# A change to a kernel

A Trainium2 kernel in raw Bass. Each change is traced through the code before it is run; then its result is given, and at the end why.

## The inputs

From the reference program:

~~~python
D_MODEL = 1024
BATCH = 1
SEQ = 512
DEPTH = 1
CHUNK = 64
N_ATTN_HEADS = 8
HEAD_DIM = 64
ATTN_WIDTH = N_ATTN_HEADS * HEAD_DIM
CONV_GROUPS = 8
CONV_WIDTH_CH = 512
CONV_K = 3
Q_BLOCK = 128
FFN_HIDDEN = int(math.ceil(8 * D_MODEL / 3 / 256) * 256)
RMS_EPS = 1e-6
_COLS = [ATTN_WIDTH, ATTN_WIDTH, ATTN_WIDTH, N_ATTN_HEADS,
         CONV_WIDTH_CH, CONV_WIDTH_CH, CONV_WIDTH_CH,
         D_MODEL, D_MODEL]
IN_COLS = sum(_COLS)
_SPLITS = list(np.cumsum(_COLS)[:-1])
N_MIXERS = 2
EXPAND = 2
BRANCH = EXPAND * D_MODEL
EPS = 1e-6
DA_HEAD = 64
DA_HEADS = BRANCH // (2 * DA_HEAD)
DA_VDIM = 2 * DA_HEAD
S5_GROUP = 16
S5_GROUPS = BRANCH // S5_GROUP
S5_STATE = 64
S5_CHUNK = 128
DT_MIN = 1e-3
DT_MAX = 1e-1
_drawn_inputs = setup_inputs
def setup_inputs(seed=0):
    out = dict(first_inputs(seed))
    for name, value in second_inputs(seed + 1).items():
        if name != "x":
            out[name + "_2"] = value
    return out
def setup_inputs(seed=0):
    import zlib
    import numpy as np
    out = dict(_drawn_inputs(seed))
    spreads = {}
    factors = {'l0_norm_g_2': 5.251,
     'l0_q_norm_g_2': 8.0,
     'l0_k_norm_g_2': 8.0,
     'l0_lam_q1_2': 8.0,
     'l0_lam_k1_2': 8.0,
     'l0_lam_q2_2': 38.344,
     'l0_lam_k2_2': 30.376,
     'l0_head_norm_g_2': 25.613}
    for name, (base, spread) in spreads.items():
        noise = np.random.default_rng([zlib.crc32(name.encode()), seed]).standard_normal(out[name].shape)
        drawn = base * np.exp(spread * noise) if base else spread * noise
        out[name] = __import__('jax').numpy.asarray(drawn.astype(out[name].dtype))
    for name, factor in factors.items():
        out[name] = (out[name] * factor).astype(out[name].dtype)
    return out
~~~

## The kernel

This version passes the check below. Parts that the changes do not touch are left out, as marked.

~~~python
from contextlib import ExitStack
import concourse.bass as bass
from concourse import mybir
F32 = mybir.dt.float32
F32R = mybir.dt.float32r
ACT = mybir.ActivationFunctionType
ALU = mybir.AluOpType
AX_X = mybir.AxisListType.X
P = 128
S = 512
D = 1024
TB = S // P
KD = D // P
FF = 2816
KF = FF // P
E2 = 2048
EPS = 1e-6
MASKED = -1e37
H1 = 8
H2 = 16
LAM0 = 0.2
QSEG = [0, 128, 384, 768]
KSEG = [0, 512, 896, 1152]
CAUSAL = 1280
C_Q, C_K, C_V, C_F, C_GB, C_GC, C_HC, C_SC, C_SA = 0, 512, 1024, 1536, 1544, 2056, 2568, 3080, 4104
PJ, SB, TBK = [0, 1, 2, 3], [4, 5], [6, 7]
HI4 = SB + TBK
PROJECTIONS = {"v", "qk", "cv", "gt", "br", "wo", "bo", "gu", "gp", "dn", "pj", "w2"}
BLOCKS = ["B11", "T3", "B21", "T2", "T1", "T4", "B22"]
BANKS = [0, 1, 0, 2, 3, 4, 3]
SUMS = ["T3", "T2", "T1", "T4"]
RING = [2, 3, 6, 7, 0, 1, 4, 5]
LASTJ = 10
class Once:
    def __init__(self, e):
        self.e, self.seen = e, {}
    def wait_ge(self, sem, value):
        if value > self.seen.get(sem.name, 0):
            self.seen[sem.name] = value
            self.e.wait_ge(sem, value)
class Half:
    def __init__(self, nk, nc, parts, special=None):
        self.nk, self.nc, self.parts, self.special = nk, nc, parts, special
        self.step = max(1, 512 // nc)
        self.pool = False
        self.pre = None
        self.cut = 0
        self.done = 0
        self.slot = None
        self.behind = None
        self.last = None
def row_bc(ap, n):
    return ap.rearrange("(a d) -> a d", a=1).to_broadcast([P, n])
def kview(w, k0, nk, c0, ncols):
    return w.rearrange("(k p) n -> p k n", p=P)[:, k0:k0 + nk, c0:c0 + ncols]
def flat(t):
    return t.rearrange("p a b -> p (a b)")
# ... lines 58 to 84 left out
        self.mix = len(self.h)
# ... lines 86 to 95 left out
        self.at = len(self.h)
# ... lines 97 to 107 left out
        last = len(self.h) - 1
# ... lines 109 to 125 left out
    def add(self, nk, nc, parts, special=None):
        self.h.append(Half(nk, nc, parts, special))
        return len(self.h) - 1
    def boundary(self, n, special_b, special_c):
        h = self.h
        h[n - 1].special, h[n].special = special_b, special_c
        for i, pre in enumerate(([n - 3, n - 1], [n - 2, n], [n + 1], [], [n + 2], [])):
            h[n - 4 + i].pre = pre
        h[n + 1].pool = h[n + 2].pool = True
class Order:
# ... lines 136 to 140 left out
        self.at, self.mm, n = {}, {}, {}
# ... lines 142 to 158 left out
    def put(self, *step):
        self.steps.append(step)
    def split(self, n, upto):
        if n >= len(self.W.h):
            return
        h = self.W.h[n]
        while h.cut < min(upto, h.nk):
            if h.cut == 0 and h.special is None:
                h.slot = len(self.owners) % 2
                h.behind = self.owners[-2] if len(self.owners) >= 2 else None
                self.owners.append(n)
            self.put("split", n, h.cut // h.step)
            h.cut = min(h.cut + h.step, h.nk)
    def unit(self, n, total, nkt, *name):
        h = self.W.h[n]
        for i0 in range(0, nkt, 2):
            self.put(*name, i0)
            h.last = (*name, i0)
            h.done += min(2, nkt - i0)
            for p in h.pre:
                if p < len(self.W.h):
                    self.split(p, -(-4 * self.W.h[p].nk * h.done // (3 * total)))
            if i0 + 2 < nkt:
                yield
    def finish(self, gen):
        for _ in gen:
            pass
    def advance(self, gen, n):
        for _ in range(n):
            next(gen, None)
    def merge(self, a, na, b, nb):
        live, due = True, 0
        for _ in a:
            due += nb
            while live and due >= na:
                due -= na
                live = next(b, b) is not b
        self.finish(b)
    def bank(self):
        self.turns += 1
        return self.spare[self.turns % len(self.spare)]
    def whole(self):
        W, put, finish, advance, merge = self.W, self.put, self.finish, self.advance, self.merge
# ... lines 202 to 227 left out
        finish(kproj)
        put("gains1")
        put("pad")
        merge(self.conv_and_gates(), 60, self.attn1(), 8 * 10 + 11)
        self.spare.pop()
        for j in range(4):
            for i in range(2):
# ... lines 235 to 283 left out
    def qk(self, which):
        for a in range(2):
            for j in range(4):
                yield from self.unit(2 + 2 * which + a, 16, 4, "qk", which, a, j)
                if a == 1:
                    self.put("qko", which, j)
                yield
    def conv_and_gates(self):
        n = self.W.cv
        for j in range(4):
            for a in range(2):
                for i in range(3):
                    yield from self.unit(n, 12, 4, "cv", j, a, i)
                    if a == 1:
                        self.put("cvo", j, i)
                    yield
                n += 1
        for i, m in ((0, 0), (0, 1), (1, 0)):
            yield from self.gate(0, i, m)
    def gate(self, j, i, m):
        yield from self.unit(self.W.gt + 3 * j + i, 16, 8, "gt", j, i, m)
        self.put("th", j, i, m)
        yield
    def attn1(self):
        self.put("rb", 0, self.bank())
        for h in range(H1 + 1):
            now, last = h < H1, h >= 1
            if not now:
                for _ in range(3):
                    yield
            for qb in range(TB):
                if now:
                    self.put("sc", h, qb, self.bank())
                    if qb:
                        self.put("dv", h, qb - 1)
                    yield
                for kb in ((), (0, 1), (2, 3), ())[qb]:
                    if last:
                        self.put("tu", h - 1, kb, self.bank())
                        yield
            if h + 1 < H1:
                self.put("rb", h + 1, self.bank())
                yield
            if last:
                self.put("pv", h - 1, self.bank())
            if now:
                self.put("dv", h, 3)
            yield
    def block_end(self, blk, nA, after, ahead):
        put = self.put
        put("bsq", blk)
        for tb in range(3):
            put("xr", blk, tb)
        put("tg", blk)
        for step in range(TB + 2):
            if step < TB:
                self.finish(self.unit(nA, 16, 4, "bo", blk, 0, step))
            else:
                self.advance(after, ahead[step - TB])
            if step == 1:
                put("xr", blk, 3)
            if step >= 2:
                put("ht", blk + 1, step - 2)
            if step < TB:
                self.finish(self.unit(nA + 1, 16, 4, "bo", blk, 1, step))
                put("ch", blk, step)
            if step == TB - 1:
                put("xn", blk)
# ... lines 352 to 410 left out
    def gate2(self):
        if self.og_wait:
            self.put("ga", self.og_wait.pop(), self.bank())
    def slot(self, h):
        put = self.put
        now, last, out = h < H2, 1 <= h <= H2, 2 <= h
# ... lines 417 to 455 left out
    def slots(self, a, b):
        for h in range(a, b):
            yield from self.slot(h)
    def w2_units(self, c, k, tbs=range(TB)):
        for tb in tbs:
            yield from self.unit(self.W.w2[c, k], 16, 4, "w2", c, k, tb)
            if k == 3:
                self.put("yo", c, tb)
            yield
    def w2_first(self):
        for k in range(3):
            yield from self.w2_units(0, k)
def build(nc, A, out, x1_d, x2_d, ot_d):
# ... lines 469 to 473 left out
    W = Weights(A, ot_v)
    H = W.h
    order = Order(W)
    STEPS, MM = order.steps, order.mm
    with ExitStack() as ctx:
        def sbuf(stack, name, shape, dt=F32):
            return stack.enter_context(nc.sbuf_tensor(name, shape, dt))
        def both(stack, name, shape):
            with ExitStack() as c:
                plain = sbuf(c, f"{name}_f", shape)
            return plain, sbuf(stack, name, shape, F32R)
        def sem(name):
            return ctx.enter_context(nc.semaphore(name))
        ps = [ctx.enter_context(nc.psum_tensor(f"ps{i}", [P, 512], F32)) for i in range(8)]
        ident = sbuf(ctx, "ident", [P, P])
# ... lines 489 to 499 left out
        mix = ExitStack()
        gpost = sbuf(mix, "gpost", [P, D])
        gpre = sbuf(mix, "gpre", [P, D])
        qh, ql, kh, kl = (sbuf(mix, n, [P, 4, S], F32R) for n in ("qh", "ql", "kh", "kl"))
        vh, vl = (sbuf(mix, n, [P, TB, 512], F32R) for n in ("vh", "vl"))
        yah, yal = (sbuf(mix, n, [P, 4, S], F32R) for n in ("yah", "yal"))
        sx = [sbuf(mix, f"sx{i}", [P, CAUSAL]) for i in range(2)]
        bt = [sbuf(mix, f"bt{i}", [P, CAUSAL]) for i in range(2)]
        pth_f, pth = both(mix, "pth", [P, CAUSAL])
        ptl_f, ptl = both(mix, "ptl", [P, CAUSAL])
        ctb_f, ctb = both(mix, "ctb", [P, 2 * S])
        cth, ctl = ctb[0:H1, 0:S], ctb[0:H1, S:2 * S]
        id8 = sbuf(mix, "id8", [H1, H1], F32R)
        cwt = sbuf(mix, "cwt", [P, 4, 3])
        bfb = sbuf(mix, "bfb", [P, H1])
        fx, fe, logf, cq = (sbuf(mix, n, [P, 32]) for n in ("fx", "fe", "logf", "cq"))
        nm, ls, rl = (sbuf(mix, n, [P, 8]) for n in ("nm", "ls", "rl"))
# ... lines 517 to 532 left out
        sl_f, sl = [t[0] for t in sl], [t[1] for t in sl]
# ... lines 534 to 572 left out
        QK_USED = lambda g: 16 * g + 16
# ... lines 574 to 578 left out
        def wide(n):
            h = H[n]
            return special[h.special] if h.special else (whi[h.slot][:, :], wlo[h.slot][:, :])
        def chunk(n, c):
            h = H[n]
            return slice(c * h.step * h.nc, min((c + 1) * h.step, h.nk) * h.nc)
        HTH, HTL = (lambda k: hth[:, k, :]), (lambda k: htl[:, k, :])
        YAH, YAL = (lambda k: yah[:, k, :]), (lambda k: yal[:, k, :])
        YBH, YBL = (lambda k: qh[:, k, :]), (lambda k: ql[:, k, :])
        MGH = lambda k: (kh if k < 4 else vh)[:, k % 4, :]
        MGL = lambda k: (kl if k < 4 else vl)[:, k % 4, :]
        GUH, GUL = (lambda k: guh[:, k, :]), (lambda k: gul[:, k, :])
        def OTH(k):
            return (hth[:, k, :] if k < 8 else qkh[0][:, k - 8, :] if k < 12 else
                    (x12[0][0][:], x12[0][1][:], qkh[1][:, 0, :], qkh[1][:, 1, :])[k - 12])
        def OTL(k):
            return (htl[:, k, :] if k < 8 else qkl[0][:, k - 8, :] if k < 12 else
                    (x12[1][0][:], x12[1][1][:], qkl[1][:, 0, :], qkl[1][:, 1, :])[k - 12])
# ... lines 597 to 601 left out
        gpre_in, gpost_in, small_in, y_out = sem("gpre_in"), sem("gpost_in"), sem("small_in"), sem("y_out")
        xo_in = [sem(f"xo_in{i}") for i in range(4)]
        ot_out = [sem(f"ot_out{i}") for i in range(2)]
        const, ident_made, tab_made, utri_made, tab0_made, ones_made = (
            sem(n) for n in ("const", "ident_made", "tab_made", "utri_made", "tab0_made", "ones_made"))
        warm_a, sq0, var0, pow0, xn0 = (sem(n) for n in ("warm_a", "sq0", "var0", "pow0", "xn0"))
        ht_pe, ht_hi, ht_lo = sem("ht_pe"), sem("ht_hi"), sem("ht_lo")
        v_hi, v_lo, qk_hi, qk_lo = (sem(n) for n in ("v_hi", "v_lo", "qk_hi", "qk_lo"))
        wf_hi, wf_lo, id8_made, fm_pe, ft_a, ft_pe = (sem(n) for n in ("wf_hi", "wf_lo", "id8_made", "fm_pe", "ft_a", "ft_pe"))
# ... lines 611 to 613 left out
        rb_pe, bias_d, sc_pe, max_d, exp_a, rec_d, pn_a, tu_pe, pt_hi, pt_lo, pv_pe, yb_hi, yb_lo = (
            sem(n) for n in ("rb_pe", "bias_d", "sc_pe", "max_d", "exp_a", "rec_d", "pn_a", "tu_pe", "pt_hi", "pt_lo",
                             "pv_pe", "yb_hi", "yb_lo"))
# ... lines 617 to 628 left out
        ss_pe, hvar_d, hpow_p, og_p, to_pe, ot_d2, ot_hi, ot_lo, yo_d = (
            sem(n) for n in ("ss_pe", "hvar_d", "hpow_p", "og_p", "to_pe", "ot_d2", "ot_hi", "ot_lo", "yo_d"))
        SMALL = 16 * 14
        HT = lambda blk, tb: 8 * blk + 2 * tb + 2
        HT_ALL = lambda blk: 8 * blk + 8
        MG_ALL = 8
        SPLITS = [16, 18, 0, 2, 4, 6, 8, 10, 12, 14, 20]
        GU = lambda k: SPLITS.index(k - k % 2) + 1
        BLOCK = lambda j, p: 7 * (j - 1) + p
        COMB = lambda j, i: 7 * (j - 1) + i
        U2, U3, C22, C21, GU1, C12, GU0 = range(1, 8)
        PRODUCT = lambda j, p: MM["gp", j, p, 3]
        BANK = lambda j, p: RING[(5 * (j - 1) + BANKS[p]) % 8]
# ... lines 642 to 649 left out
        S_LO = [None, 1, None, 2, 3, None, 4]
        def slot_of(j, p):
            s = (first_slot + BLOCK(j, p)) % 4
            cs = slice(1024 * (s % 2), 1024 * (s % 2) + 1024)
            return whi[s // 2][:, cs], wlo[s // 2][:, cs]
        def b_block(j, name):
            n = W.mix + 2 * j + int(name[1]) - 1
            c = 256 * (int(name[2]) - 1)
            return raw[n % 3][:, :].rearrange("p (k n) -> p k n", n=512)[:, :, c:c + 256]
        def t_place(j, name):
            return ts[(4 * (j - 1) + SUMS.index(name)) % 3][:, :, :]
        def block_of(j, p):
            return (b_block if BLOCKS[p][0] == "B" else t_place)(j, BLOCKS[p])
        four = lambda ap: ap.rearrange("p (k n) -> p k n", n=256)
        pair = lambda ap: ap.rearrange("p (k n) -> p k n", n=256)
        MIX_DONE = H[W.mix - 1].done
        DN_DONE = H[W.dn + 11].done
# ... lines 667 to 681 left out
        BO = lambda blk, tb: MM["bo", blk, 1, tb, 2]
        BSQ = lambda blk, tb, i: 12 * blk + (tb + 1 if i == 0 else 4 + 2 * tb + i)
        BVAR = lambda blk, tb, i: 12 * blk + 3 * tb + i
        BPOW = lambda blk, tb, i: 8 * blk + 2 * tb + i
        TG = lambda blk, tb, i: 8 * blk + 2 * tb + 1 + i
        XN = lambda blk, tb: 4 * blk + tb + 1
        RES = lambda blk, tb: 4 * blk + tb + 1
        block = ctx.enter_context(nc.Block())
        @block.tensor
        def _(e):
            pe = Once(e)
            free = {}
            def claim(b):
                for s, v in free.pop(b, ()):
                    pe.wait_ge(s, v)
# ... lines 697 to 716 left out
            EVERY = slice(0, S)
            for s in STEPS:
# ... lines 719 to 774 left out
                elif kind == "cum":
                    pe.wait_ge(f_d, 2)
                    pe.wait_ge(utri_made, 2)
                    for tb in range(TB):
                        m = e.matmul(ps[TBK[1]][0:H1, P * tb:S], logf[:, 8 * tb:8 * tb + 8], utri[:, 0:S - P * tb],
# ... lines 780 to 795 left out
                elif kind == "rb":
                    h, b = a
                    claim(b)
                    pe.wait_ge(ct_lo, 1)
                    pe.wait_ge(id8_made, 1)
                    l8 = id8[:, h:h + 1].to_broadcast([H1, P])
                    e.matmul(ps[b][:, :], l8, cth, start=True, stop=False)
                    e.matmul(ps[b][:, :], l8, ctl, start=False, stop=True).then_inc(rb_pe, 1)
                    free[b] = [(bias_d, 4 * h + 4)]
                elif kind == "sc":
                    h, qb, b = a
                    j, r, n = h // 2, slice(64 * (h % 2), 64 * (h % 2) + 64), P * (qb + 1)
                    qs, o = slice(P * qb, n), ps[b][:, 0:n]
                    claim(b)
                    pe.wait_ge(qk_lo, 4 + j + 1)
                    e.matmul(o, qh[r, j, qs], kh[r, j, 0:n], start=True, stop=False)
                    e.matmul(o, qh[r, j, qs], kl[r, j, 0:n], start=False, stop=False)
                    e.matmul(o, ql[r, j, qs], kh[r, j, 0:n], start=False, stop=True).then_inc(sc_pe, 1)
                    free[b] = [(max_d, 4 * h + qb + 1)]
                elif kind == "tu":
                    h, kb, b = a
                    claim(b)
                    for qb in range(kb, TB):
                        pe.wait_ge(pn_a, 4 * h + qb + 1)
                        m = e.transpose(ps[b][:, P * (qb - kb):P * (qb - kb) + P],
                                        sx[h % 2][:, QSEG[qb] + P * kb:QSEG[qb] + P * kb + P], ident[:])
                    m.then_inc(tu_pe, 1)
                    free[b] = [(pt_lo, 4 * h + kb + 1)]
                elif kind == "pv":
# ... lines 825 to 844 left out
                elif kind == "br":
                    j, m2, i, i0 = a
                    b = (SB, TBK)[i][m2]
                    if i0 == 0:
# ... lines 849 to 851 left out
                        else:
                            pe.wait_ge(yb_lo, H1)
                    three(W.gt + 3 * j + 2, ps[b][:, :], P * m2, False, (YAH, YBH)[i], (YAL, YBL)[i], 0, EVERY, True,
                          True, range(4 * i, 4 * i + 4), i0).then_inc(mm, 1)
                    free[b] = [(mg_d, 3 * (2 * j + m2) + 1 + i)]
                elif kind == "wo":
# ... lines 858 to 865 left out
                elif kind == "bo":
                    blk, i, tb, i0 = a
                    E = ends[blk]
# ... lines 869 to 871 left out
                    three(E["nA"] + i, ps[HI4[tb]][:, :], 0, True, E["xh"], E["xl"], E["kA"] + 4 * i,
                          slice(P * tb, P * tb + P), E["first"] and i == 0, i == 1, R4, i0).then_inc(mm, 1)
                    free[HI4[tb]] = [(tg_d, TG(blk, tb, 1))]
                elif kind == "gu":
# ... lines 876 to 1017 left out
        def _(e):
            act = Once(e)
            def copy(out, in_, **how):
                return e.activation(out, in_, ACT.Copy, **how)
            e.dma_start(gpre[:], row_bc(A["norm_mix_pre"][0], D)).then_inc(gpre_in, 16)
            for tb in (1, 2):
                e.dma_start(xs0[tb], x_v[tb]).then_inc(x_in[tb], 16)
            act.wait_ge(const, 1)
            e.activation(st[:, 62:63], neghalf[:, 0:1], ACT.Exp).then_inc(warm_a, 1)
            for s in STEPS:
                kind, a = s[0], s[1:]
                if kind == "split":
# ... lines 1030 to 1032 left out
                    if c == 0:
# ... lines 1034 to 1036 left out
                        elif h.behind is not None:
                            act.wait_ge(mm, h.behind)
                    copy(wide(n)[0][:, cs], raw[n % 3][:, cs]).then_inc(hi, 1)
                elif kind == "normed":
                    tb, = a
                    act.wait_ge(x_in[tb], 16)
                    act.wait_ge(warm_a, 1)
                    act.wait_ge(sq0, tb)
                    e.activation(bt[1][:, 0:D], xs0[tb], ACT.Square, accum_out=st_at(8 * tb)).then_inc(sq0, 1)
                elif kind == "ht":
                    blk, tb = a
# ... lines 1048 to 1052 left out
                elif kind == "vo":
                    tb, = a
                    act.wait_ge(mm, MM["v", 1, tb, 2])
                    copy(vh[:, tb, :], ps[PJ[tb]][:, :]).then_inc(v_hi, 1)
                elif kind == "wf":
                    act.wait_ge(small_in, SMALL)
                    copy(wfh[:], wfr[:]).then_inc(wf_hi, 1)
                    act.wait_ge(ident_made, 1)
                    copy(id8[:], ident[0:H1, 0:H1]).then_inc(id8_made, 1)
                elif kind == "qko":
                    which, j = a
                    act.wait_ge(mm, MM["qk", which, 1, j, 2])
                    if which:
                        act.wait_ge(mm, H[3].done)
                    copy((qh, kh)[which][:, j, :], ps[PJ[j]][:, :], scale=(0.125, 1.0)[which]).then_inc(qk_hi, 1)
                elif kind == "fm":
                    act.wait_ge(fm_pe, 1)
                    copy(cv[0:H1, :], ps[TBK[1]][0:H1, :]).then_inc(ft_a, 1)
                elif kind == "ft":
                    act.wait_ge(f_d, 1)
                    e.activation(fe[:], fx[:], ACT.Abs).then_inc(f_a, 1)
                    act.wait_ge(f_a, 1)
                    e.activation(fe[:], fe[:], ACT.Exp, scale=-1.0).then_inc(f_a, 1)
                    act.wait_ge(f_a, 2)
                    e.activation(fe[:], fe[:], ACT.Ln, bias=1.0).then_inc(f_a, 1)
                elif kind == "lam":
                    act.wait_ge(lam_d, 3)
                    e.activation(lam[:, 2:4], lam[:, 0:2], ACT.Exp).then_inc(lam_a, 1)
                elif kind == "cum":
                    act.wait_ge(ct_pe, 1)
                    copy(cth, ps[TBK[1]][0:H1, :], scale=-1.0).then_inc(ct_hi, 1)
                elif kind == "gains1":
                    act.wait_ge(ht_lo, HT_ALL(0))
                    e.dma_start(gpost[:], row_bc(A["norm_mix_post"][0], D)).then_inc(gpost_in, 16)
                    e.dma_start(gpre[:], row_bc(A["norm_ffn_pre"][0], D)).then_inc(gpre_in, 16)
                elif kind == "cvo":
                    j, t = a
                    if t == 0:
# ... lines 1091 to 1095 left out
                        else:
                            act.wait_ge(ya_lo, j)
                        copy(zt[:, 2:S + 2], ps[PJ[0]][:, :]).then_inc(gc_a, 1)
                    elif t == 2:
                        act.wait_ge(cv_d, 5 * j + 5)
                        copy(yah[:, j, :], cv[:]).then_inc(ya_hi, 1)
                elif kind == "sc":
                    h, qb, b = a
                    sl, c = sx[h % 2][:, QSEG[qb]:QSEG[qb] + P * (qb + 1)], 4 * (h % 2) + qb
                    act.wait_ge(max_d, 4 * h + qb + 1)
                    e.activation(sl, sl, ACT.Exp, bias=nm[:, c:c + 1], scale=-1.0,
                                 accum_out=ls[:, c:c + 1]).then_inc(exp_a, 1)
                elif kind == "dv":
                    h, qb = a
                    sl, c = sx[h % 2][:, QSEG[qb]:QSEG[qb] + P * (qb + 1)], 4 * (h % 2) + qb
                    act.wait_ge(rec_d, 4 * h + qb + 1)
                    copy(sl, sl, scale=rl[:, c:c + 1]).then_inc(pn_a, 1)
                elif kind == "tu":
                    h, kb, b = a
                    n = S - P * kb
                    act.wait_ge(tu_pe, 4 * h + kb + 1)
                    act.wait_ge(lam_d, 5)
                    act.wait_ge(pv_pe, h)
                    copy(pth[:, KSEG[kb]:KSEG[kb] + n], ps[b][:, 0:n]).then_inc(pt_hi, 1)
                elif kind == "pv":
                    h, b = a
                    j, r = h // 2, slice(64 * (h % 2), 64 * (h % 2) + 64)
                    act.wait_ge(pv_pe, h + 1)
                    act.wait_ge(sc_pe, 4 * h + 4)
                    copy(qh[r, j, :], ps[b][r, :]).then_inc(yb_hi, 1)
                elif kind == "th":
                    j, i, m2 = a
                    act.wait_ge(mm, MM["gt", j, i, m2, 6])
                    if j == 0:
                        act.wait_ge(tu_pe, 4 * H1 - (4 if i == 0 else 0))
                    else:
                        act.wait_ge(mg_d, 3 * (2 * j - 1) + 1 + i)
                    e.activation(sx[i][:, 512 * m2:512 * m2 + 512], ps[PJ[2 * i + m2]][:, :], ACT.Tanh,
                                 scale=0.5).then_inc(tanh_a, 1)
                elif kind == "mg":
                    j, m2 = a
                    k = 2 * j + m2
                    act.wait_ge(mg_d, 3 * k + 3)
                    act.wait_ge(yb_lo, H1)
                    copy(MGH(k), bt[0][:, 512 * m2:512 * m2 + 512], scale=0.5).then_inc(mg_hi, 1)
                elif kind == "bsq":
                    blk, = a
                    E = ends[blk]
                    for tb in range(TB):
                        act.wait_ge(mm, E["m0"](tb))
                        act.wait_ge(bsq_a, BSQ(blk, tb, 0) - 1)
                        e.activation(E["junk"], ps[PJ[tb]][:, :], ACT.Square,
                                     accum_out=st_at(8 * tb + 2)).then_inc(bsq_a, 1)
                elif kind == "xr":
                    blk, tb = a
# ... lines 1151 to 1161 left out
                elif kind == "ch":
# ... lines 1163 to 1165 left out
                    act.wait_ge(bsq_a, BSQ(blk, tb, 1) - 1)
                    e.activation(E["junk"], ps[HI4[tb]][:, :], ACT.Square, accum_out=st_at(o + 1)).then_inc(bsq_a, 1)
                    act.wait_ge(res_d, RES(blk, tb))
                    e.activation(E["tms"][tb % 3], E["xs"][tb], ACT.Square, accum_out=st_at(8 * tb)).then_inc(bsq_a, 1)
                    e.dma_start(E["dst"][tb], E["xs"][tb]).then_inc(x_out[tb], 16)
                elif kind == "guo":
# ... lines 1172 to 1179 left out
                elif kind == "hs":
                    for to, count in ((2, 2), (1, 4), (0, 5), (3, 6)):
                        act.wait_ge(s_d, count)
                        copy(sh[to][:, :, :], sl_f[to][:, :, :]).then_inc(s_hi, 1)
                elif kind == "ws":
                    j, p = a
# ... lines 1186 to 1308 left out
        def _(e):
            dve = Once(e)
            def lower(out, src, hi_part):
                return e.tensor_tensor(out, src, hi_part.bitcast(F32), ALU.subtract)
            def lower_scaled(out, src, scale, hi_part):
                return e.scalar_tensor_tensor(out, src, scale, hi_part.bitcast(F32), ALU.mult, ALU.subtract)
            def times_gain(blk, tb, i):
                E = ends[blk]
# ... lines 1317 to 1329 left out
            def scaled(blk, tb):
                E = ends[blk]
                dve.wait_ge(bpow_p, BPOW(blk, tb, 2))
                dve.wait_ge(bsq_a, BSQ(blk, tb, 2))
                dve.wait_ge(gpre_in, 16 * (blk + 2))
                e.scalar_tensor_tensor(E["tms"][tb % 3], E["xs"][tb], st_at(8 * tb + 1), E["gpre"], ALU.mult,
                                       ALU.mult).then_inc(bxn_d, 1)
            for s in STEPS:
# ... lines 1338 to 1373 left out
                elif kind == "ft":
# ... lines 1375 to 1381 left out
                    dve.wait_ge(f_d, 1)
                    e.scalar_tensor_tensor(logf[:], fx[:], 0.0, fe[:], ALU.min, ALU.subtract).then_inc(f_d, 1)
                elif kind == "lam":
                    dve.wait_ge(small_in, SMALL)
# ... lines 1386 to 1396 left out
                elif kind == "cum":
                    dve.wait_ge(ct_hi, 1)
                    lower_scaled(ctl, ps[TBK[1]][0:H1, :], -1.0, cth).then_inc(ct_lo, 1)
                    dve.wait_ge(cq_pe, 1)
                    e.tensor_copy(cq[:], ps[TBK[0]][:, 0:32]).then_inc(cq_d, 1)
# ... lines 1402 to 1426 left out
                elif kind == "rb":
                    h, b = a
                    dve.wait_ge(rb_pe, h + 1)
                    dve.wait_ge(cq_d, 1)
                    dve.wait_ge(tab0_made, 2)
                    if h >= 2:
                        dve.wait_ge(max_d, 4 * h - 4)
                    else:
                        dve.wait_ge(ht_lo, HT_ALL(0))
                    for qb in range(TB):
                        n = P * (qb + 1)
                        e.scalar_tensor_tensor(
                            bt[h % 2][:, QSEG[qb]:QSEG[qb] + n], ps[b][:, 0:n], cq[:, 8 * qb + h:8 * qb + h + 1],
                            tab0[:, 384 - P * qb:S], ALU.add, ALU.add).then_inc(bias_d, 1)
                elif kind == "sc":
                    h, qb, b = a
                    n, c = P * (qb + 1), 4 * (h % 2) + qb
                    cs = slice(QSEG[qb], QSEG[qb] + n)
                    dve.wait_ge(sc_pe, 4 * h + qb + 1)
                    dve.wait_ge(bias_d, 4 * h + 4)
                    if h >= 2:
                        dve.wait_ge(tu_pe, 4 * h - 4)
                    e.tensor_tensor_reduce(
                        out=sx[h % 2][:, cs], in0=ps[b][:, 0:n], in1=bt[h % 2][:, cs], scale=-1.0, scalar=3e38,
                        op0=ALU.add, op1=ALU.min, accum_out=nm[:, c:c + 1]).then_inc(max_d, 1)
                elif kind == "dv":
                    h, qb = a
                    c = 4 * (h % 2) + qb
                    dve.wait_ge(exp_a, 4 * h + qb + 1)
                    e.reciprocal(rl[:, c:c + 1], ls[:, c:c + 1]).then_inc(rec_d, 1)
                elif kind == "tu":
                    h, kb, b = a
                    n = S - P * kb
# ... lines 1460 to 1462 left out
                elif kind == "pv":
                    h, b = a
                    j, r = h // 2, slice(64 * (h % 2), 64 * (h % 2) + 64)
                    dve.wait_ge(yb_hi, h + 1)
                    lower(ql[r, j, :], ps[b][r, :], qh[r, j, :]).then_inc(yb_lo, 1)
                elif kind == "mg":
                    j, m2 = a
                    k, ms = 2 * j + m2, slice(512 * m2, 512 * m2 + 512)
                    dve.wait_ge(mm, MM["br", j, m2, 0, 2])
                    dve.wait_ge(tanh_a, 4 * j + 4)
                    dve.wait_ge(yb_lo, H1)
                    if k >= 1:
                        dve.wait_ge(mg_lo, k)
# ... lines 1476 to 1480 left out
                    dve.wait_ge(mg_d, 3 * k + 2)
                    e.tensor_tensor(bt[0][:, ms], bt[0][:, ms], bt[1][:, ms], ALU.add).then_inc(mg_d, 1)
                    dve.wait_ge(mg_hi, k + 1)
                    lower_scaled(MGL(k), bt[0][:, ms], 0.5, MGH(k)).then_inc(mg_lo, 1)
                elif kind == "tg":
                    times_gain(a[0], 0, 0)
# ... lines 1487 to 1663 left out
        def _(e):
            pool = Once(e)
            def power(t, n):
                return e.tensor_tensor(t, t, neghalf[:, 0:n], ALU.pow)
            e.memset(neghalf[:], -0.5).then_inc(const, 1)
            e.memset(ident[:], 0.0).then_inc(const, 1)
            e.iota(tab[:], pattern=[[1, S]], base=-384, channel_multiplier=-1,
                   allow_small_or_imprecise_dtypes=True).then_inc(const, 1)
            e.memset(ones[:], 1.0).then_inc(ones_made, 1)
            pool.wait_ge(const, 3)
            e.affine_select(out=ident[:], in_=ident[:], compare_op=ALU.not_equal, fill=1.0, base=0, pattern=[[-1, P]],
                            channel_multiplier=1).then_inc(ident_made, 1)
            e.affine_select(out=tab[:], in_=tab[:], compare_op=ALU.is_ge, fill=MASKED, base=384, pattern=[[-1, S]],
                            channel_multiplier=1).then_inc(tab_made, 1)
            e.memset(utri[:], 1.0).then_inc(utri_made, 1)
            pool.wait_ge(utri_made, 1)
            e.affine_select(out=utri[:], in_=utri[:], compare_op=ALU.is_ge, fill=0.0, base=0, pattern=[[1, S]],
                            channel_multiplier=-1).then_inc(utri_made, 1)
            e.memset(tab0[:], 0.0).then_inc(tab0_made, 1)
            pool.wait_ge(tab0_made, 1)
            e.affine_select(out=tab0[:], in_=tab0[:], compare_op=ALU.is_ge, fill=MASKED, base=384, pattern=[[-1, S]],
                            channel_multiplier=1).then_inc(tab0_made, 1)
            for s in STEPS:
                kind, a = s[0], s[1:]
                if kind == "split" and H[a[0]].pool:
                    n, c = a
# ... lines 1690 to 1735 left out
                elif kind == "ab":
                    h, = a
                    pool.wait_ge(tab_made, 1)
                    pool.wait_ge(ht_lo, HT_ALL(2))
                    for q in range(TB):
# ... lines 1741 to 1808 left out
NAMES = ["x", "norm_mix_pre", "norm_mix_post", "w_in", "b_f", "conv_w", "w_branch", "w_out", "norm_ffn_pre",
         "norm_ffn_post", "w_gate_up", "w_down", "l0_norm_g_2", "l0_w_in_2", "l0_q_norm_g_2", "l0_k_norm_g_2",
         "l0_lam_q1_2", "l0_lam_k1_2", "l0_lam_q2_2", "l0_lam_k2_2", "l0_head_norm_g_2", "l0_w_out_2"]
def kernel(**inputs):
# ... lines 1813 to 1817 left out
    for name in NAMES:
        a = np.ascontiguousarray(inputs[name])
        arrays[f"in_{name}"] = a
        A[name] = nc.dram_tensor(f"in_{name}", a.shape, F32, kind="ExternalInput").ap()
    out = nc.dram_tensor("out_dram", (1, S, D), F32, kind="ExternalOutput").ap()
    x1_d = nc.dram_tensor("x1_dram", (S, D), F32, kind="Internal").ap()
    x2_d = nc.dram_tensor("x2_dram", (S, D), F32, kind="Internal").ap()
    ot_d = nc.dram_tensor("ot_dram", (E2, S), F32, kind="Internal").ap()
# ... lines 1826 to 1829 left out
~~~

## The check

Each version is built for the chip and then run in the instruction-level simulator with its race detector on. The run must end, and the outputs must be finite and agree with the reference within bounds. A version can fail by a data race, a semaphore race, a deadlock, NaN or inf, wrong values, a read of memory that it has not written, or a refusal by the build. The simulator fills memory that was never written with NaN and refuses most reads of bytes that still belong to an earlier tile. The race detector takes semaphore waits and drains, with what follows from them, as order. Queue order serves between TensorE's matmuls and transposes, except in the row-tile case below; on another engine it does not order a compute instruction's write after an earlier compute instruction's read, whatever the distance. It also counts as data races, when nothing orders them, two engines on one PSUM bank and 32-partition quadrant, reads included; two matmuls from different row tiles of one tiling mode into one bank and quadrant; and two Pool instructions in which different Q7 cores both read or both write the same 16 partitions, the cores being counted from each operand's start partition. A wait on an engine's compute instruction covers its earlier compute instructions. Most reads of SBUF or PSUM bytes last written under another tensor's name are refused, padding included.

## Change 1, to the kernel above

~~~diff
--- before.py
+++ after.py
@@ -228,7 +228,7 @@
         finish(kproj)
         put("gains1")
         put("pad")
-        merge(self.conv_and_gates(), 60, self.attn1(), 8 * 10 + 11)
+        merge(self.conv_and_gates(), 60, self.attn1(), 2 + 4 * (2 + 10) + 4 * 5 - 2)
         self.spare.pop()
         for j in range(4):
             for i in range(2):
@@ -305,30 +305,39 @@
         self.put("th", j, i, m)
         yield
     def attn1(self):
-        self.put("rb", 0, self.bank())
-        for h in range(H1 + 1):
-            now, last = h < H1, h >= 1
-            if not now:
-                for _ in range(3):
+        put = self.put
+        put("rb", 0, self.bank())
+        yield
+        put("rb", 1, self.bank())
+        yield
+        for j in range(H1 // 2 + 1):
+            now, last = j < H1 // 2, j >= 1
+            if last:
+                for _ in range(2):
                     yield
-            for qb in range(TB):
-                if now:
-                    self.put("sc", h, qb, self.bank())
-                    if qb:
-                        self.put("dv", h, qb - 1)
+                for h in (2 * j - 2, 2 * j - 1):
+                    for kb in range(TB):
+                        put("tu", h, kb, self.bank())
+                        yield
+                        if kb == 0 and h % 2:
+                            put("pv", h - 1, self.bank())
+                            yield
+                put("pv", 2 * j - 1, self.bank())
+                yield
+            if now:
+                for ev in range(3):
+                    put("sc", j, ev, self.bank(), self.bank())
+                    if ev:
+                        put("dv", j, ev - 1)
                     yield
-                for kb in ((), (0, 1), (2, 3), ())[qb]:
-                    if last:
-                        self.put("tu", h - 1, kb, self.bank())
+                for h in (2 * j + 2, 2 * j + 3):
+                    if h < H1:
+                        put("rb", h, self.bank())
+                        if h % 2 == 0:
+                            put("dv", j, 2)
                         yield
-            if h + 1 < H1:
-                self.put("rb", h + 1, self.bank())
-                yield
-            if last:
-                self.put("pv", h - 1, self.bank())
-            if now:
-                self.put("dv", h, 3)
-            yield
+                if j + 1 == H1 // 2:
+                    put("dv", j, 2)
     def block_end(self, blk, nA, after, ahead):
         put = self.put
         put("bsq", blk)
@@ -509,7 +518,7 @@
         ptl_f, ptl = both(mix, "ptl", [P, CAUSAL])
         ctb_f, ctb = both(mix, "ctb", [P, 2 * S])
         cth, ctl = ctb[0:H1, 0:S], ctb[0:H1, S:2 * S]
-        id8 = sbuf(mix, "id8", [H1, H1], F32R)
+        id8 = sbuf(mix, "id8", [P, H1], F32R)
         cwt = sbuf(mix, "cwt", [P, 4, 3])
         bfb = sbuf(mix, "bfb", [P, H1])
         fx, fe, logf, cq = (sbuf(mix, n, [P, 32]) for n in ("fx", "fe", "logf", "cq"))
@@ -602,8 +611,9 @@
         gpre_in, gpost_in, small_in, y_out = sem("gpre_in"), sem("gpost_in"), sem("small_in"), sem("y_out")
         xo_in = [sem(f"xo_in{i}") for i in range(4)]
         ot_out = [sem(f"ot_out{i}") for i in range(2)]
-        const, ident_made, tab_made, utri_made, tab0_made, ones_made = (
-            sem(n) for n in ("const", "ident_made", "tab_made", "utri_made", "tab0_made", "ones_made"))
+        const, ident_made, tab_made, utri_made, tab0_made, ones_made, ctb_made = (
+            sem(n) for n in ("const", "ident_made", "tab_made", "utri_made", "tab0_made", "ones_made",
+                             "ctb_made"))
         warm_a, sq0, var0, pow0, xn0 = (sem(n) for n in ("warm_a", "sq0", "var0", "pow0", "xn0"))
         ht_pe, ht_hi, ht_lo = sem("ht_pe"), sem("ht_hi"), sem("ht_lo")
         v_hi, v_lo, qk_hi, qk_lo = (sem(n) for n in ("v_hi", "v_lo", "qk_hi", "qk_lo"))
@@ -629,6 +639,9 @@
         ss_pe, hvar_d, hpow_p, og_p, to_pe, ot_d2, ot_hi, ot_lo, yo_d = (
             sem(n) for n in ("ss_pe", "hvar_d", "hpow_p", "og_p", "to_pe", "ot_d2", "ot_hi", "ot_lo", "yo_d"))
         SMALL = 16 * 14
+        QBS1 = [(0, 1), (2,), (3,)]
+        SC1 = lambda h, ev: 6 * (h // 2) + 2 * ev + h % 2 + 1
+        AT1 = lambda h, qb: 8 * (h // 2) + (2 * (h % 2) + qb if qb < 2 else 2 * qb + h % 2) + 1
         HT = lambda blk, tb: 8 * blk + 2 * tb + 2
         HT_ALL = lambda blk: 8 * blk + 8
         MG_ALL = 8
@@ -798,25 +811,32 @@
                     claim(b)
                     pe.wait_ge(ct_lo, 1)
                     pe.wait_ge(id8_made, 1)
-                    l8 = id8[:, h:h + 1].to_broadcast([H1, P])
-                    e.matmul(ps[b][:, :], l8, cth, start=True, stop=False)
-                    e.matmul(ps[b][:, :], l8, ctl, start=False, stop=True).then_inc(rb_pe, 1)
+                    l8 = id8[:, h:h + 1].to_broadcast([P, P])
+                    e.matmul(ps[b][:, :], l8, ctb[:, 0:S], start=True, stop=False)
+                    e.matmul(ps[b][:, :], l8, ctb[:, S:2 * S], start=False, stop=True).then_inc(rb_pe, 1)
                     free[b] = [(bias_d, 4 * h + 4)]
                 elif kind == "sc":
-                    h, qb, b = a
-                    j, r, n = h // 2, slice(64 * (h % 2), 64 * (h % 2) + 64), P * (qb + 1)
-                    qs, o = slice(P * qb, n), ps[b][:, 0:n]
-                    claim(b)
+                    j, ev, b0, b1 = a
+                    claim(b0)
+                    claim(b1)
                     pe.wait_ge(qk_lo, 4 + j + 1)
-                    e.matmul(o, qh[r, j, qs], kh[r, j, 0:n], start=True, stop=False)
-                    e.matmul(o, qh[r, j, qs], kl[r, j, 0:n], start=False, stop=False)
-                    e.matmul(o, ql[r, j, qs], kh[r, j, 0:n], start=False, stop=True).then_inc(sc_pe, 1)
-                    free[b] = [(max_d, 4 * h + qb + 1)]
+                    for qb in QBS1[ev]:
+                        n = P * (qb + 1)
+                        c, qs = P if qb == 1 else 0, slice(P * qb, n)
+                        for i in range(3):
+                            for m in range(2):
+                                r, o = slice(64 * m, 64 * m + 64), ps[(b0, b1)[m]][:, c:c + n]
+                                mark = e.matmul(o, (ql if i == 2 else qh)[r, j, qs], (kl if i == 1 else kh)[r, j, 0:n],
+                                                start=i == 0, stop=i == 2)
+                                if i == 2 and qb == QBS1[ev][-1]:
+                                    mark.then_inc(sc_pe, 1)
+                    for m in range(2):
+                        free[(b0, b1)[m]] = [(max_d, AT1(2 * j + m, QBS1[ev][-1]))]
                 elif kind == "tu":
                     h, kb, b = a
                     claim(b)
                     for qb in range(kb, TB):
-                        pe.wait_ge(pn_a, 4 * h + qb + 1)
+                        pe.wait_ge(pn_a, AT1(h, TB - 1))
                         m = e.transpose(ps[b][:, P * (qb - kb):P * (qb - kb) + P],
                                         sx[h % 2][:, QSEG[qb] + P * kb:QSEG[qb] + P * kb + P], ident[:])
                     m.then_inc(tu_pe, 1)
@@ -1058,7 +1078,7 @@
                     act.wait_ge(small_in, SMALL)
                     copy(wfh[:], wfr[:]).then_inc(wf_hi, 1)
                     act.wait_ge(ident_made, 1)
-                    copy(id8[:], ident[0:H1, 0:H1]).then_inc(id8_made, 1)
+                    copy(id8[:], ident[:, 0:H1]).then_inc(id8_made, 1)
                 elif kind == "qko":
                     which, j = a
                     act.wait_ge(mm, MM["qk", which, 1, j, 2])
@@ -1080,6 +1100,7 @@
                     e.activation(lam[:, 2:4], lam[:, 0:2], ACT.Exp).then_inc(lam_a, 1)
                 elif kind == "cum":
                     act.wait_ge(ct_pe, 1)
+                    act.wait_ge(ctb_made, 1)
                     copy(cth, ps[TBK[1]][0:H1, :], scale=-1.0).then_inc(ct_hi, 1)
                 elif kind == "gains1":
                     act.wait_ge(ht_lo, HT_ALL(0))
@@ -1100,16 +1121,20 @@
                         act.wait_ge(cv_d, 5 * j + 5)
                         copy(yah[:, j, :], cv[:]).then_inc(ya_hi, 1)
                 elif kind == "sc":
-                    h, qb, b = a
-                    sl, c = sx[h % 2][:, QSEG[qb]:QSEG[qb] + P * (qb + 1)], 4 * (h % 2) + qb
-                    act.wait_ge(max_d, 4 * h + qb + 1)
-                    e.activation(sl, sl, ACT.Exp, bias=nm[:, c:c + 1], scale=-1.0,
-                                 accum_out=ls[:, c:c + 1]).then_inc(exp_a, 1)
+                    j, ev, b0, b1 = a
+                    for h in (2 * j, 2 * j + 1):
+                        for qb in QBS1[ev]:
+                            sl, c = sx[h % 2][:, QSEG[qb]:QSEG[qb] + P * (qb + 1)], 4 * (h % 2) + qb
+                            act.wait_ge(max_d, AT1(h, qb))
+                            e.activation(sl, sl, ACT.Exp, bias=nm[:, c:c + 1], scale=-1.0,
+                                         accum_out=ls[:, c:c + 1]).then_inc(exp_a, 1)
                 elif kind == "dv":
-                    h, qb = a
-                    sl, c = sx[h % 2][:, QSEG[qb]:QSEG[qb] + P * (qb + 1)], 4 * (h % 2) + qb
-                    act.wait_ge(rec_d, 4 * h + qb + 1)
-                    copy(sl, sl, scale=rl[:, c:c + 1]).then_inc(pn_a, 1)
+                    j, ev = a
+                    for h in (2 * j, 2 * j + 1):
+                        for qb in QBS1[ev]:
+                            sl, c = sx[h % 2][:, QSEG[qb]:QSEG[qb] + P * (qb + 1)], 4 * (h % 2) + qb
+                            act.wait_ge(rec_d, AT1(h, qb))
+                            copy(sl, sl, scale=rl[:, c:c + 1]).then_inc(pn_a, 1)
                 elif kind == "tu":
                     h, kb, b = a
                     n = S - P * kb
@@ -1121,7 +1146,7 @@
                     h, b = a
                     j, r = h // 2, slice(64 * (h % 2), 64 * (h % 2) + 64)
                     act.wait_ge(pv_pe, h + 1)
-                    act.wait_ge(sc_pe, 4 * h + 4)
+                    act.wait_ge(sc_pe, SC1(h, 2))
                     copy(qh[r, j, :], ps[b][r, :]).then_inc(yb_hi, 1)
                 elif kind == "th":
                     j, i, m2 = a
@@ -1430,7 +1455,7 @@
                     dve.wait_ge(cq_d, 1)
                     dve.wait_ge(tab0_made, 2)
                     if h >= 2:
-                        dve.wait_ge(max_d, 4 * h - 4)
+                        dve.wait_ge(max_d, AT1(h - 2, TB - 1))
                     else:
                         dve.wait_ge(ht_lo, HT_ALL(0))
                     for qb in range(TB):
@@ -1439,21 +1464,26 @@
                             bt[h % 2][:, QSEG[qb]:QSEG[qb] + n], ps[b][:, 0:n], cq[:, 8 * qb + h:8 * qb + h + 1],
                             tab0[:, 384 - P * qb:S], ALU.add, ALU.add).then_inc(bias_d, 1)
                 elif kind == "sc":
-                    h, qb, b = a
-                    n, c = P * (qb + 1), 4 * (h % 2) + qb
-                    cs = slice(QSEG[qb], QSEG[qb] + n)
-                    dve.wait_ge(sc_pe, 4 * h + qb + 1)
-                    dve.wait_ge(bias_d, 4 * h + 4)
-                    if h >= 2:
-                        dve.wait_ge(tu_pe, 4 * h - 4)
-                    e.tensor_tensor_reduce(
-                        out=sx[h % 2][:, cs], in0=ps[b][:, 0:n], in1=bt[h % 2][:, cs], scale=-1.0, scalar=3e38,
-                        op0=ALU.add, op1=ALU.min, accum_out=nm[:, c:c + 1]).then_inc(max_d, 1)
+                    j, ev, b0, b1 = a
+                    for h in (2 * j, 2 * j + 1):
+                        for qb in QBS1[ev]:
+                            n, c, at = P * (qb + 1), 4 * (h % 2) + qb, P if qb == 1 else 0
+                            cs = slice(QSEG[qb], QSEG[qb] + n)
+                            dve.wait_ge(sc_pe, SC1(h, ev))
+                            dve.wait_ge(bias_d, 4 * h + 4)
+                            if h >= 2:
+                                dve.wait_ge(tu_pe, 4 * h - 4)
+                            e.tensor_tensor_reduce(
+                                out=sx[h % 2][:, cs], in0=ps[(b0, b1)[h % 2]][:, at:at + n], in1=bt[h % 2][:, cs],
+                                scale=-1.0, scalar=3e38, op0=ALU.add, op1=ALU.min,
+                                accum_out=nm[:, c:c + 1]).then_inc(max_d, 1)
                 elif kind == "dv":
-                    h, qb = a
-                    c = 4 * (h % 2) + qb
-                    dve.wait_ge(exp_a, 4 * h + qb + 1)
-                    e.reciprocal(rl[:, c:c + 1], ls[:, c:c + 1]).then_inc(rec_d, 1)
+                    j, ev = a
+                    for h in (2 * j, 2 * j + 1):
+                        for qb in QBS1[ev]:
+                            c = 4 * (h % 2) + qb
+                            dve.wait_ge(exp_a, AT1(h, qb))
+                            e.reciprocal(rl[:, c:c + 1], ls[:, c:c + 1]).then_inc(rec_d, 1)
                 elif kind == "tu":
                     h, kb, b = a
                     n = S - P * kb
@@ -1683,6 +1713,7 @@
             pool.wait_ge(tab0_made, 1)
             e.affine_select(out=tab0[:], in_=tab0[:], compare_op=ALU.is_ge, fill=MASKED, base=384, pattern=[[-1, S]],
                             channel_multiplier=1).then_inc(tab0_made, 1)
+            e.memset(ctb[:].bitcast(F32), 0.0).then_inc(ctb_made, 1)
             for s in STEPS:
                 kind, a = s[0], s[1:]
                 if kind == "split" and H[a[0]].pool:
~~~

### Trace

1. The hunks in order.
- `merge` weight becomes 2+48+20-2 = 68.
- `attn1` works on head pairs. `sc` takes two banks, `dv` takes (j, ev), and `tu`/`pv` of a pair follow in the next j.
- `id8` grows to [P, 8].
- Semaphore `ctb_made` is new, as are `QBS1`, `SC1` and `AT1`.
- PE `rb` contracts 128 rows of `ctb`. PE `sc` alternates partition halves into b0/b1. `tu` waits `AT1(h, 3)`.
- ACT: `id8` copy, `ctb_made` wait, `sc`, `dv`, `pv`.
- DVE: `rb` wait, `sc`, `dv`.
- Pool: memset of `ctb`.

2. Yield count. `attn1` starts with 2. For j=0, three `sc` and two `rb` give 5, reaching 7. For j=1, 2 + 8 `tu` + 2 `pv` = 12, plus 5, reaches 24; j=2 reaches 41. For j=3, 12 then 3 reaches 56, and j=4 adds 12, total 68. The conv side is 24*2 + 3*4 = 60. Both agree with the arguments.

3. Do the counts match the issue order? DVE for j=0, ev=0 handles h0 qb0, h0 qb1, h1 qb0, h1 qb1. `AT1` gives 1, 2, 3, 4. For ev=1 it gives 5, 6, and for ev=2 it gives 7, 8. For j=3 the last are 31, 32. `max_d`, `exp_a`, `rec_d` and `pn_a` use the same loops. `sc_pe` rises at m=0 then m=1 of each event: 1,2 / 3,4 / 5,6. `SC1(1,2)` = 6 and `SC1(7,2)` = 24. The counts hold.

4. Could the PSUM groups of one bank disturb each other? In ev=0, qb=0 fills columns 0:128 and qb=1 fills 128:384, inside 512. The qb=1 `start` clears the bits of the bank. The Trainium skill's PSUM page says bits are cleared, not data, and the qb=0 group is already stopped. Its sum stays.

5. Do two row tiles meet in a bank? m=0 reads partitions 0:64 and writes only b0; m=1 reads 64:128 and writes only b1. The two `self.bank()` calls are consecutive, hence distinct if the spare list has two or more. Both banks are claimed first. DVE reads b0 after `SC1(2j, ev)`, the last m=0 matmul, while m=1 still writes b1. No shared bank arises. The frees use `AT1(2j+m, last qb)`, the last DVE read of that bank.

6. Are `sx`, `nm`, `ls`, `rl` and `bt` reused safely? `sc` for h=2 waits `tu_pe >= 4`, all transposes of head 0; h=3 waits 8; h=7 waits 24. Each transpose waited `pn_a` at `AT1(h,3)`, behind the exponentials, reciprocals and scale copies of that head. `rb` h=2 waits `max_d >= 7`, the last read of `bt[0]` by head 0; h=3 waits 8. `pv` writes `qh[r, j]` after `SC1(h,2)`, the last read of that half. `ql` follows `yb_hi`.

7. `pth` keeps its wait `pv_pe >= h`. ACT's `tu(1,0)` waits for `pv(0)`, listed one step later. PE reaches `pv(0)` without that copy, since `tu(1,0)` on PE needs only its bank and `pn_a`. `pv(0)` needs head 0's parts, made before. No cycle, given a bank freed by earlier steps.

8. Can the early `th` hang ACT? `th(0,0,0)` needs `tu_pe >= 28` and follows conv yield 51, when the attention side has floor(51*68/60) = 57 yields. `dv(3,2)` comes before yield 57, so it is issued. `tu(6,0..3)` come at yields 59..62, after the `th`. PE must then do four transposes without ACT. With five spare banks they take banks last used by `sc(3,*)`, freed by `max_d` from steps before `th`. With four they also do. The printed conv drains use `PJ[0]` and three t values, and the gates in the merge use `PJ[0..2]`; that leaves bank 3 plus `HI4` plausible, and `self.spare.pop()` fits five. The list itself is left out.

9. What else must PE do before `tu(6,3)`? Conv yields 53..55 bring `gt(0,0,1)` parts 0, 2, 4, whose weight half already served m=0. DVE may stall on a later split that needs ACT, but the four bank frees precede it. `tu_pe` reaches 28. For `th(0,1,0)`, after yield 59 the attention side is at 66, and `tu(7,3)` is at 67. Its bank in a five rotation was `tu(6,3)`'s, freed by `pt_lo` 28, whose ACT copy precedes this `th`. In a four rotation it was `tu(7,0)`'s, also earlier. `tu_pe` reaches 32, so the suspected hang closes for either count.

10. `rb` operands. `ident[:, 0:H1]` is 128 by 8 with zeros below row 7, so `id8` adds zero terms. `ctb` rows 8..127 need finite bytes under that name. `e.memset(ctb[:].bitcast(F32), 0.0)` writes all 1024 columns; ACT waits `ctb_made` before `cth`; DVE `ctl` follows `ct_hi`; PE waits `ct_lo`. So the memset precedes both row writes and the matmuls. 0*0 adds nothing.

11. Does anything else touch those bytes? `ctb_f` shares the address through `both`. A phase-0 use of `ctb_f` (say in `xs0`) would race with the early memset or leave another name on rows 8..127. The definitions of `xs0` and `tms` are left out. A use after attention, as the three `tms` tiles would suggest, is harmless. No printed line shows an early use.

12. Are the operands legal? The memset writes float32 into an F32R tensor later fed to a matmul; the Trainium skill does not say whether the build refuses a producer of that type. Zero is unchanged by rounding. Another reader of the whole `id8` in the left-out part of `cum` would now see 128 rows; every printed use has been adapted. `id8` grows in partitions only, costing no bytes per partition.

13. Weighing. The counts, bank ownership and the two early `th` waits close. The riskiest new access is the 128-row read of `ctb`, closed by `act.wait_ge(ctb_made, 1)` followed by `ct_hi` and `ct_lo`. What stays open is an unseen early use of `ctb_f` and the type of the memset. The forecast is a pass, with those reservations.

Verdict before the run: it passes the check (chance of passing: 62 in 100).

### Result

The version passed the check. It also gave the right result on a Trainium2 chip.

## Why change 1 passed

A near version read memory that it had not written, or went out of bounds:

~~~text
RuntimeError: Attempt to read data for sbuf tensor ctb (id: 41) accessed memory that's potentially conflicting with
  - ctb_f (line 489, 
~~~

From that version to this one:

~~~diff
--- before.py
+++ after.py
@@ -1714,5 +1714,5 @@
             e.affine_select(out=tab0[:], in_=tab0[:], compare_op=ALU.is_ge, fill=MASKED, base=384, pattern=[[-1, S]],
                             channel_multiplier=1).then_inc(tab0_made, 1)
-            e.memset(ctb_f[:], 0.0).then_inc(ctb_made, 1)
+            e.memset(ctb[:].bitcast(F32), 0.0).then_inc(ctb_made, 1)
             for s in STEPS:
                 kind, a = s[0], s[1:]
~~~

The `rb` matmul now contracts 128 rows: `l8 = id8[:, h:h + 1].to_broadcast([P, P])` against `ctb[:, 0:S]` and `ctb[:, S:2 * S]`. The printed per-step writers of `ctb`, the `cth` copy and the `ctl` `lower_scaled`, fill rows 0 to 7 only. Rows 8 to 127 must be finite, because a zero weight does not cancel NaN, and they must be written under the name that is read.

`e.memset(ctb[:].bitcast(F32), 0.0).then_inc(ctb_made, 1)` does both. `both` frees the plain tensor before it makes the F32R one, so `ctb_f` and `ctb` are two names for one place. The near version zeroed `ctb_f[:]`; the message refuses a read of `ctb` as conflicting with `ctb_f`. The `rb` matmul is the likely reader, since the message is cut off before it names one. The rule that most reads of bytes last written under another tensor's name are refused is the check's, and the message shows it.

Order is closed too: `act.wait_ge(ctb_made, 1)` precedes the `cth` copy, `ctl` waits `ct_hi`, and `rb` waits `ct_lo`. The weights are clean because `copy(id8[:], ident[:, 0:H1])` has zeros below row 7.

The near version on a chip: not run. The naming rule comes from the checker, not from a skill page.

The trace in hindsight. The forecast was right. Step 10 decided it: it asked for finite bytes "under that name" and quoted the memset through `ctb`, which is exactly where the near version differs. Recounted: 2+5+17+17+15+12 = 68 attention yields and 48+12 = 60 conv yields; 57 attention yields at the first `th`, 66 at the third, with the last head-7 `tu` at 67. Steps 8 and 9 rested on a guess at the left-out spare list, and step 11 on left-out users of `ctb_f`. The result settles that no early use of `ctb_f` conflicts in this build, that the bitcast float32 memset is accepted for a tensor a matmul reads, that unseen code tolerates the taller `id8`, and that the two early `th` waits do not hang.

To carry over. When a matmul is widened to rows its data never filled, check that those rows are zeroed before the read, ordered by a semaphore, and written through the same tensor name that the matmul reads, not through an alias of the same bytes.
